# A change to a kernel

A Trainium2 kernel in Tile. Each change is traced through the code before it is run; then its result is given, and at the end why.

## The inputs

From the reference program:

~~~python
D_MODEL = 1024
BATCH = 1
SEQ = 512
DEPTH = 2
N_A = DEPTH // 2
N_B = DEPTH - N_A
DIFF_HEADS = 8
DIFF_HEAD_DIM = 64
DIFF_V_DIM = 2 * DIFF_HEAD_DIM
DIFF_QK_WIDTH = DIFF_HEADS * 2 * DIFF_HEAD_DIM
DIFF_V_WIDTH = DIFF_HEADS * DIFF_V_DIM
MLA_HEADS = 8
MLA_NOPE = 128
MLA_ROPE = 64
MLA_V = 128
Q_LORA = 384
KV_LORA = 256
D_FF = 4 * D_MODEL
ROPE_THETA = 10000.0
EPS = 1e-6
SUBLN_EPS = 1e-5
Q_BLOCK = 128
kernel_name = "yoco_diffattn_mla_hybrid"
_drawn_inputs = setup_inputs
def setup_inputs(seed: int = 0) -> dict:
    key = jax.random.key(seed)
    ks = jax.random.split(key, 24)
    return {
        "x": jax.random.normal(ks[0], (BATCH, SEQ, D_MODEL), jnp.float32),
        "attn_norm_g": _g(ks[1], (DEPTH, D_MODEL)),
        "w_qkv_a": _w(ks[2], (N_A, D_MODEL, 2 * DIFF_QK_WIDTH + DIFF_V_WIDTH), D_MODEL),
        "lambda_q1": 0.1 * jax.random.normal(ks[3], (N_A, DIFF_HEAD_DIM), jnp.float32),
        "lambda_k1": 0.1 * jax.random.normal(ks[4], (N_A, DIFF_HEAD_DIM), jnp.float32),
        "lambda_q2": 0.1 * jax.random.normal(ks[5], (N_A, DIFF_HEAD_DIM), jnp.float32),
        "lambda_k2": 0.1 * jax.random.normal(ks[6], (N_A, DIFF_HEAD_DIM), jnp.float32),
        "subln_g": _g(ks[7], (N_A, DIFF_V_DIM)),
        "w_o_a": _w(ks[8], (N_A, DIFF_V_WIDTH, D_MODEL), DIFF_V_WIDTH),
        "kv_in_norm_g": _g(ks[9], (D_MODEL,)),
        "w_dkv": _w(ks[10], (D_MODEL, KV_LORA + MLA_ROPE), D_MODEL),
        "kv_norm_g": _g(ks[11], (KV_LORA,)),
        "w_ukv": _w(ks[12], (KV_LORA, MLA_HEADS * (MLA_NOPE + MLA_V)), KV_LORA),
        "w_dq": _w(ks[13], (N_B, D_MODEL, Q_LORA), D_MODEL),
        "q_norm_g": _g(ks[14], (N_B, Q_LORA)),
        "w_uq": _w(ks[15], (N_B, Q_LORA, MLA_HEADS * (MLA_NOPE + MLA_ROPE)), Q_LORA),
        "w_o_b": _w(ks[16], (N_B, MLA_HEADS * MLA_V, D_MODEL), MLA_HEADS * MLA_V),
        "mlp_norm_g": _g(ks[17], (DEPTH, D_MODEL)),
        "w_up": _w(ks[18], (DEPTH, D_MODEL, D_FF), D_MODEL),
        "w_down": _w(ks[19], (DEPTH, D_FF, D_MODEL), D_FF),
        "final_norm_g": _g(ks[20], (D_MODEL,)),
    }
def setup_inputs(seed=0):
    import zlib
    import numpy as np
    out = dict(_drawn_inputs(seed))
    spreads = {}
    factors = {'lambda_q1': 2.863,
     'lambda_q2': 8.0,
     'subln_g': 3.788,
     'kv_in_norm_g': 8.0,
     'kv_norm_g': 8.0,
     'q_norm_g': 8.0,
     'mlp_norm_g': 2.678,
     'final_norm_g': 2.941}
    for name, (base, spread) in spreads.items():
        noise = np.random.default_rng([zlib.crc32(name.encode()), seed]).standard_normal(out[name].shape)
        drawn = base * np.exp(spread * noise) if base else spread * noise
        out[name] = __import__('jax').numpy.asarray(drawn.astype(out[name].dtype))
    for name, factor in factors.items():
        out[name] = (out[name] * factor).astype(out[name].dtype)
    return out
~~~

## The kernel

This version passes the check below.

~~~python
import math
from contextlib import ExitStack
import numpy as np
import concourse.bass as bass
import concourse.tile as tile
from concourse import mybir
from concourse._compat import with_exitstack
F32 = mybir.dt.float32
F32R = mybir.dt.float32r
AF = mybir.ActivationFunctionType
ALU = mybir.AluOpType
P = 128
T = 512
NT = T // P
D = 1024
KD = D // P
DFF = 4096
NH = 8
HD = 64
EPS = 1e-6
SUBLN_EPS = 1e-5
LAMBDA_INIT = 0.8 - 0.6 * math.exp(-0.3 * 0)
SCALE_A = HD ** -0.5
SCALE_B = (128 + 64) ** -0.5
MASKED = -1e30
KEY_RESTS = 3
G_ATTN_A, G_ATTN_B, G_MLP_A, G_MLP_B, G_KVIN, G_KV, G_Q, G_SUB = 0, 8, 16, 24, 32, 40, 42, 45
G_ROWS = 46
class Engines:
    class Ordered:
        def __init__(self, owner, engine):
            self.owner, self.engine = owner, engine
        def __getattr__(self, name):
            op = getattr(self.engine, name)
            if name == "dma_start" or not self.owner.kept:
                return op
            def call(*args, **kw):
                return self.owner.tc.keep_in_program_order(op(*args, **kw))
            return call
    def __init__(self, tc):
        self.tc, self.kept = tc, False
        self.sync = tc.nc.sync
        self.vector, self.scalar, self.tensor, self.gpsimd = (
            self.Ordered(self, e) for e in (tc.nc.vector, tc.nc.scalar, tc.nc.tensor, tc.nc.gpsimd))
class Weights:
    RAW, DEPTH = 4, 3
    def __init__(self, nc, pool, size):
        self.nc, self.pool, self.size = nc, pool, size
        self.specs, self.raws, self.parts = [], [], []
        self.taken = self.split = 0
        self.eng = nc.vector
    def add(self, name, shape, loads, beside=False, outs=None, eng=None):
        self.specs.append((name, shape, loads, beside, outs, eng or self.eng))
        return len(self.specs) - 1
    def tile(self, dt, name, tag, shape, bufs):
        n = shape[1] * shape[2]
        assert n <= self.size, (name, shape)
        t = self.pool.tile([P, self.size], dt, name=name, tag=tag, bufs=bufs)
        return t[:, :n].rearrange("p (a b) -> p a b", b=shape[2])
    def load(self, upto):
        while len(self.raws) < min(upto, len(self.specs)):
            name, shape, loads, *_ = self.specs[len(self.raws)]
            raw = self.tile(F32, name + "r", "raw", shape, self.RAW)
            for to, src in loads:
                self.nc.sync.dma_start(raw[to], src)
            self.raws.append(raw)
    def prep_h(self, upto):
        while len(self.parts) < min(upto, len(self.specs)):
            n = len(self.parts)
            self.load(n + 1)
            name, shape, _, beside, outs, eng = self.specs[n]
            h = self.tile(F32R, name + "h", "wh", (P, shape[1], shape[2] * (2 if beside else 1)), self.DEPTH)
            l = h if beside else self.tile(F32R, name + "l", "wl", shape, self.DEPTH)
            for d, v in outs or [(lambda t: t[:, :, :shape[2]], lambda t: t)]:
                self.nc.scalar.copy(d(h), v(self.raws[n]))
            self.parts.append((h, l))
    def prep(self, upto):
        self.prep_h(upto)
        while self.split < min(upto, len(self.specs)):
            n = self.split
            name, shape, _, beside, outs, eng = self.specs[n]
            h, l = self.parts[n]
            to = l[:, :, shape[2]:] if beside else l
            for d, v in outs or [(lambda t: t[:, :, :shape[2]], lambda t: t)]:
                eng.tensor_sub(d(to), v(self.raws[n]), d(h).bitcast(F32))
            self.raws[n] = None
            self.split += 1
            self.load(n + 1 + self.RAW)
    def get(self, n):
        assert n == self.taken, (n, self.taken, self.specs[n][0])
        self.taken += 1
        self.prep(n + 1)
        got, self.parts[n] = self.parts[n], None
        return got
    def ahead(self):
        self.prep(self.taken + 1)
class Filler:
    def __init__(self, jobs):
        self.gen = self.chain(jobs)
        self.left = sum(c for c, _ in jobs)
        self.debt = 0.0
    @staticmethod
    def chain(jobs):
        for _, job in jobs:
            yield from job()
    def pull(self, us):
        self.debt += us
        while self.debt > 0:
            c = next(self.gen, None)
            if c is None:
                self.left = self.debt = 0.0
                return
            self.debt -= c
            self.left -= c
    def drain(self):
        self.pull(1e9)
class Later:
    def __init__(self):
        self.now, self.count, self.due = 0.0, 0, []
    def add(self, us, fn):
        self.count += 1
        self.due.append((self.now + us, self.count, fn))
        self.due.sort(key=lambda d: d[:2])
    def spent(self, us):
        self.now += us
        while self.due and self.due[0][0] <= self.now:
            self.due.pop(0)[2]()
    def flush(self):
        while self.due:
            self.due.pop(0)[2]()
class Weave:
    def __init__(self, later):
        self.active, self.later, self.fill = [], later, None
    def tick(self, share, fill):
        n = max(1, len(self.active))
        for t in list(self.active):
            if next(t, StopIteration) is StopIteration:
                self.active.remove(t)
            else:
                fill.pull(share / n)
        if not self.active:
            fill.pull(share)
    def run(self, tasks, per, fill, marks):
        total, n = fill.left, 0
        self.fill = fill
        while n < len(tasks) * per or self.active:
            if n % per == 0 and n < len(tasks) * per:
                self.active.insert(0, tasks[n // per])
            (n0, us0), (n1, us1) = next(((p, q) for p, q in zip(marks, marks[1:]) if n < q[0]), (marks[-1],) * 2)
            target = us1 if n1 == n0 else us0 + (us1 - us0) * (n + 1 - n0) / (n1 - n0)
            self.tick(max(0.0, target - (total - fill.left)), fill)
            n += 1
        fill.drain()
    def need(self, there):
        while not there():
            if self.fill.left > 0:
                self.fill.pull(3 * PASS * 512)
            else:
                self.later.flush()
def side(jobs, task, every):
    fill = Filler(jobs)
    while next(task, StopIteration) is not StopIteration:
        fill.pull(every)
    fill.drain()
ALL = slice(None)
UNIT = 1152
PASS = 0.000422
POOL, DVE = (lambda nc: nc.gpsimd), (lambda nc: nc.vector)
SPACE = 0.5
OUT_US = (2.3, 2.6)
ROPE_US = (7, 9.0)
AT_TABLES = 3.5
AT_B = (6.5, 10.0)
AT_U = (19.0, 22.0)
AT_C = (29.0, 30.5)
ROPE_E = (POOL, POOL)
W_E = POOL
FIRST_E = (DVE, DVE, DVE, POOL, DVE, POOL)
FIRST_BE = (DVE, DVE, DVE, POOL)
LAT_E = (DVE, DVE)
KV_TAGS = ("tr", "s")
V0_TAGS = ("o", "s")
QR_TAG = "tr"
OP_TAGS = ("acc", "s", "acc", "s", "acc")
FIRST_A, FIRST_B = 8.0, 6.0
LAG_A = (2, 1, 2, 2)
LAG_B = (1, 1, 2, 2)
LAG_N = (2, 2, 4, 1)
MARKS_A = ((0, 8.0), (56, 104.0), (76, 128.0))
MARKS_B = ((0, 3.0), (24, 22.5), (36, 36.2), (48, 38.0), (70, 54.0))
ORDER_A = (1, 2, 4, 3, 9, 5, 10, 6, 11, 7)
@with_exitstack
def trunk(ctx: ExitStack, tc: tile.TileContext, io: dict, out: bass.AP):
    nc = Engines(tc)
    PSUM = bass.MemoryType.PSUM
    const = ctx.enter_context(tc.tile_pool(name="const", bufs=1))
    wp = ctx.enter_context(tc.tile_pool(name="wp", bufs=1))
    ap = ctx.enter_context(tc.tile_pool(name="ap", bufs=1))
    ps = ctx.enter_context(tc.tile_pool(name="ps", bufs=1, space=PSUM))
    NBIG = 43
    BANKS = {"acc": 3, "s": 2, "tr": 2, "o": 1}
    def big(name, dt=F32):
        return ap.tile([P, T], dt, name=name, tag="big", bufs=NBIG)
    def small(name, n=8):
        return ap.tile([P, n], F32, name=name, tag="small", bufs=48)
    def bank(name, tag):
        return ps.tile([P, T], F32, name=name, tag=tag, bufs=BANKS[tag])
    def xs_set(name):
        t = [[ap.tile([P, 4, T], F32R, name=f"{name}{n}{m}", tag="xs", bufs=4) for m in "hl"] for n in range(2)]
        return t, [tuple(t[c // 4][m][:, c % 4, :] for m in range(2)) for c in range(KD)]
    W = Weights(nc, wp, UNIT)
    later = Later()
    weave = Weave(later)
    def w_view(w, c0, n, k0, nk):
        return w.rearrange("(k p) m -> p k m", p=P)[:, k0:k0 + nk, c0:c0 + n]
    def w_unit(w, c0, n, k0, nk, name, **kw):
        return W.add(name, (P, nk, n), [((ALL,), w_view(w, c0, n, k0, nk))], **kw)
    def w_units(w, c0, n, name, k0=0, nk=KD, step=4):
        return [(w_unit(w, c0, n, k, min(step, k0 + nk - k), f"{name}_{k}"), k - k0, min(step, k0 + nk - k))
                for k in range(k0, k0 + nk, step)]
    def rsqrt_cols(dst, ms, eps, scale=None):
        n = ms.shape[1]
        e = small("rs_e", n)
        if scale is None:
            nc.vector.tensor_scalar_add(e, ms, eps)
        else:
            nc.vector.tensor_scalar(e, ms, scale, eps, op0=ALU.mult, op1=ALU.add)
        nc.gpsimd.tensor_tensor(dst, e, mhalf.to_broadcast([P, n]), op=ALU.pow)
    def transposes(dst, src_of, n=NT):
        for i in range(n):
            nc.tensor.transpose(dst[:, i * P:(i + 1) * P], src_of(i), ident)
    def row_wide(cols, name):
        wide = big(name + "_w")
        nc.vector.tensor_copy(wide.rearrange("p (i q) -> p i q", q=P),
                              cols.unsqueeze(2).to_broadcast([P, NT, P]))
        return wide
    def row_ps(wide, name):
        dst = bank(name + "_ps", "tr")
        transposes(dst, lambda i: wide[:, i * P:(i + 1) * P])
        return dst
    def split_into(h, l, src, scale=None):
        if scale is None:
            nc.scalar.copy(h, src)
            nc.vector.tensor_sub(l, src, h.bitcast(F32))
        else:
            nc.scalar.activation(h, src, AF.Copy, scale=scale)
            nc.vector.scalar_tensor_tensor(l, src, scale, h.bitcast(F32), op0=ALU.mult, op1=ALU.subtract)
    def split(src, name, scale=None):
        h, l = big(name + "h", F32R), big(name + "l", F32R)
        split_into(h, l, src, scale)
        return h, l
    def mm3(dst, a, b, start, stop):
        (ah, al), (bh, bl) = a, b
        nc.tensor.matmul(dst, ah, bh, start=start, stop=False)
        nc.tensor.matmul(dst, ah, bl, start=False, stop=False)
        nc.tensor.matmul(dst, al, bh, start=False, stop=stop)
        us = 3 * PASS * max(256, dst.shape[-1])
        later.spent(us)
        return us
    def sub(pair, *idx):
        return tuple(t[idx] for t in pair)
    def square_sum(src, accum, first, eng=POOL):
        if first:
            nc.scalar.activation(accum, src, AF.Square)
        else:
            sq = big("sq")
            nc.scalar.activation(sq, src, AF.Square)
            eng(nc).tensor_add(accum, accum, sq)
    def col_sums(src, dst, name):
        d = bank(name + "ps", "tr")
        for i in range(NT):
            nc.tensor.matmul(d[:, 2 * i:2 * i + 2], src[:, i * P:(i + 1) * P], ones[:, 0:2].bitcast(F32),
                             start=True, stop=True)
        nc.vector.tensor_copy(dst, d[:, 0:2 * NT:2])
    def project(units, xs, name, done, n_m=2):
        nk = sum(n for _, _, n in units)
        def job():
            dsts = [bank(f"{name}_{m}", "acc") for m in range(n_m)]
            for u, k0, n in units:
                w = W.get(u)
                for m in range(n_m):
                    for k in range(n):
                        yield mm3(dsts[m], sub(w, ALL, k, slice(m * P, (m + 1) * P)), xs[k0 + k],
                                  k0 + k == 0, k0 + k == nk - 1)
                        if m == k == 0:
                            W.ahead()
                    if k0 + n == nk:
                        done(m, dsts[m])
        return nk * n_m * 3 * PASS * T, job
    def values(units, wsel, xs, nk, rcol, got, name, tags=("acc", "acc")):
        def job(ws=None):
            if ws is None:
                ws = [(W.get(u), k0, n) for u, k0, n in units]
            for pr in range(2):
                vh, vl = big(f"{name}vh{pr}", F32R), big(f"{name}vl{pr}", F32R)
                dst = bank(f"{name}vps{pr}", tags[pr])
                for ii in range(2):
                    tok = slice((2 * pr + ii) * P, (2 * pr + ii + 1) * P)
                    for w, k0, n in ws:
                        for k in range(n):
                            yield mm3(dst[:, ii * 256:(ii + 1) * 256], sub(xs[k0 + k], ALL, tok),
                                      wsel(w, k), k0 + k == 0, k0 + k == nk - 1)
                for ii in range(2):
                    def part(ii=ii, dst=dst, vh=vh, vl=vl, pr=pr):
                        cols = slice(ii * 256, (ii + 1) * 256)
                        split_into(vh[:, cols], vl[:, cols], dst[:, cols],
                                   None if rcol is None else rcol[:, 2 * pr + ii:2 * pr + ii + 1])
                    later.add(ii * SPACE, part)
                later.add(SPACE, lambda vh=vh, vl=vl: got.append((vh, vl)))
                W.ahead()
        return nk * NT * 3 * PASS * 256, job
    def v_of(got):
        return lambda hh: lambda j: sub(got[j // 2], ALL, slice((j % 2) * 256 + hh * P, (j % 2) * 256 + (hh + 1) * P))
    def out_proj(w, heads, h0, n, finish, name, tags=("acc",)):
        step = 2
        units = [w_unit(w, m * P, step * P, h0, n, f"{name}w{h0}{m}") for m in range(0, KD, step)]
        def job():
            for at, u in enumerate(units):
                wu = W.get(u)
                for m in range(step):
                    c = step * at + m
                    dst = bank(f"{name}{h0}{c}", tags[c % len(tags)])
                    for k in range(n):
                        yield mm3(dst, sub(wu, ALL, k, slice(m * P, (m + 1) * P)), heads[h0 + k], k == 0, k == n - 1)
                        if m == k == 0:
                            W.ahead()
                    nc.vector.tensor_add(res[:, c, :], dst, res[:, c, :])
                    if finish is not None:
                        finish(c)
        return n * KD * 3 * PASS * T, job
    HALVES = (slice(0, HD), slice(HD, P))
    key_heads = [0]
    key_rests = [[const.tile([P, T], F32R, name=f"krest{n}{c}") for c in range(2)] for n in range(KEY_RESTS)]
    for pair in key_rests:
        for c in range(2):
            nc.gpsimd.memset(pair[c][HALVES[1 - c], :].bitcast(F32), 0.0)
    def stack_q(t, name):
        got = [big(f"{name}s{c}", F32R) for c in range(2)]
        def step(c):
            own, other, s = HALVES[c], HALVES[1 - c], got[c]
            nc.scalar.copy(s[own, :], t[own, :])
            nc.vector.tensor_sub(s[other, :], t[own, :], s[own, :].bitcast(F32))
        return got, [lambda: step(0), lambda: step(1)]
    def stack_k(t, name):
        got = [[big(f"{name}d{c}", F32R) for c in range(2)], key_rests[key_heads[0] % len(key_rests)]]
        key_heads[0] += 1
        def step(c):
            own, other = HALVES[c], HALVES[1 - c]
            s, rest = got[0][c], got[1][c]
            nc.scalar.copy(s[own, :], t[own, :])
            nc.scalar.copy(s[other, :], t[own, :])
            nc.vector.tensor_sub(rest[own, :], t[own, :], s[own, :].bitcast(F32))
        return got, [lambda: step(0), lambda: step(1)]
    def plain(t, name):
        h, l = big(name + "h", F32R), big(name + "l", F32R)
        return (h, l), [lambda: split_into(h, l, t)]
    def mm2(dst, q, k, rest, tok, n, start):
        nc.tensor.matmul(dst, q[:, tok], k[:, :n], start=start, stop=False)
        nc.tensor.matmul(dst, q[:, tok], rest[:, :n], start=False, stop=True)
        later.spent(2 * PASS * max(256, n))
    def rope(src, tabs, got, name, parts=plain):
        cosr, sinr = tabs
        t, sw = big(name + "t"), big(name + "sw")
        def swap(b):
            o = (b ^ 1) * 32
            nc.scalar.copy(sw[b * 32:(b + 1) * 32, :], src[o:o + 32, :])
        def turn():
            ROPE_E[0](nc).tensor_mul(sw, sw, sinr)
        for b in range(4):
            later.add(b * SPACE, lambda b=b: swap(b))
        later.add(SPACE, lambda: nc.vector.tensor_mul(t, src, cosr))
        later.add(4 * SPACE, turn)
        later.add(ROPE_US[0], lambda: ROPE_E[1](nc).tensor_add(t, t, sw))
        def done():
            pair, steps = parts(t, name)
            for n, step in enumerate(steps + [lambda: got.append(pair)]):
                later.add(min(n, len(steps) - 1) * SPACE, step)
        later.add(ROPE_US[1], done)
    def tables(rb, name):
        cosr, sinr = big(name + "c"), big(name + "s")
        nc.vector.tensor_mul(cosr, cos0, rb)
        nc.vector.tensor_mul(sinr, sin0, rb)
        return cosr, sinr
    def wait(ticks):
        for _ in range(ticks):
            yield
    def softmax_parts(s, i, scale, total, name):
        n = P * (i + 1)
        st = small(name + "st", 1)
        sm = big(name + "sm")
        nc.vector.tensor_tensor_reduce(
            sm[:, :n], s[:, :n], mask[:, T - n:], -scale, 3e38, ALU.add, ALU.min, st)
        nc.scalar.activation(sm[:, :n], sm[:, :n], AF.Exp, bias=st, scale=-1.0, accum_out=total)
        return sm
    class Head:
        def __init__(self, name, at, quarter, hh):
            self.name, self.at, self.quarter, self.hh = name, at, quarter, hh
            self.o = self.a = None
    def attend(hd, a, i, lag):
        name, gq, ii = hd.name, i // 2, i % 2
        if ii == 0:
            hd.a = [ap.tile([P, 4, 2 * P], F32R, name=f"{name}at{n}{gq}", tag=f"at{n}", bufs=2) for n in "hl"]
        ath, atl = hd.a
        tr = bank(f"{name}tr{i}", "tr")
        transposes(tr, lambda j: a[:, j * P:(j + 1) * P], i + 1)
        cols = (ALL, slice(0, i + 1), slice(ii * P, (ii + 1) * P))
        src = tr[:, :(i + 1) * P].rearrange("p (j q) -> p j q", q=P)
        nc.scalar.copy(ath[cols], src)
        nc.vector.tensor_sub(atl[cols], src, ath[cols].bitcast(F32))
        if ii == 0:
            return
        yield from wait(lag)
        if gq == 0:
            hd.o = bank(name + "o", "o")
        weave.need(lambda: len(hd.quarter.v) == 2)
        vs = hd.quarter.vs(hd.hh)
        for j in range(i + 1):
            lo = P if j == i else 0
            mm3(hd.o[:, gq * 2 * P + lo:(gq + 1) * 2 * P], vs(j), (ath[:, j, lo:], atl[:, j, lo:]), j == 0, j == i)
    def task_a(hd, i, heads):
        name, n, tok = hd.name, P * (i + 1), slice(i * P, (i + 1) * P)
        qt = hd.quarter
        weave.need(lambda: len(qt.qs) > hd.hh and len(qt.ks) > hd.hh)
        q, k = qt.qs[hd.hh], qt.ks[hd.hh]
        if i == 0:
            hd.z = small(name + "z", 4)
        z0, z1 = hd.z[:, i:i + 1], small(name + "z1", 1)
        got = []
        for c in range(2):
            s = bank(f"{name}s{i}{c}", "s")
            mm2(s[:, :n], q[c], k[0][c], k[1][c], tok, n, True)
            got.append(softmax_parts(s, i, SCALE_A, (z0, z1)[c], f"{name}{i}{c}"))
        yield from wait(LAG_A[1])
        p0, p1 = got
        f = small(name + "f", 1)
        nc.vector.reciprocal(f, z1)
        nc.vector.tensor_scalar(f, f, z0, nlam, op0=ALU.mult, op1=ALU.mult)
        nc.vector.scalar_tensor_tensor(p0[:, :n], p1[:, :n], f, p0[:, :n], op0=ALU.mult, op1=ALU.add)
        yield from wait(LAG_A[2])
        yield from attend(hd, p0, i, LAG_A[3])
        if i < NT - 1:
            return
        yield from wait(LAG_N[0])
        osb = big(name + "osb")
        nc.scalar.copy(osb, hd.o)
        yield from wait(LAG_N[1])
        otok = bank(name + "otok", "tr")
        transposes(otok, lambda j: osb[:, j * P:(j + 1) * P])
        ss, r = small(name + "ss", 4), small(name + "r", 4)
        junk = big(name + "junk")
        for j in range(NT):
            cols = slice(j * P, (j + 1) * P)
            nc.scalar.activation(junk[:, cols], otok[:, cols], AF.Square, accum_out=ss[:, j:j + 1])
        e = small(name + "e", 4)
        nc.vector.scalar_tensor_tensor(e, hd.z, SUBLN_EPS, hd.z, op0=ALU.mult, op1=ALU.mult)
        nc.vector.scalar_tensor_tensor(e, ss, 1.0 / P, e, op0=ALU.mult, op1=ALU.add)
        nc.gpsimd.tensor_tensor(r, e, mhalf.to_broadcast([P, 4]), op=ALU.pow)
        yield from wait(LAG_N[2])
        wide = row_wide(r, name + "rb")
        yield from wait(LAG_N[3])
        rbo = row_ps(wide, name + "rb")
        nc.vector.scalar_tensor_tensor(osb, osb, gsub, rbo, op0=ALU.mult, op1=ALU.mult)
        heads[hd.at] = split(osb, name + "on")
    def task_b(hd, i, heads):
        name, n, tok = hd.name, P * (i + 1), slice(i * P, (i + 1) * P)
        qt = hd.quarter
        weave.need(lambda: len(qt.qs) > hd.hh and len(qt.ks) > hd.hh and qt.qr and krs)
        s = bank(f"{name}s{i}", "s")
        mm3(s[:, :n], sub(qt.qs[hd.hh], ALL, tok), sub(qt.ks[hd.hh], ALL, slice(0, n)), True, False)
        mm2(s[:, :n], qt.qr[0][hd.hh], *krs[0], tok, n, False)
        tot, rcp = small(name + "tot", 1), small(name + "rc", 1)
        p = softmax_parts(s, i, SCALE_B, tot, f"{name}{i}")
        yield from wait(LAG_B[1])
        nc.vector.reciprocal(rcp, tot)
        nc.vector.tensor_scalar_mul(p[:, :n], p[:, :n], rcp)
        yield from wait(LAG_B[2])
        yield from attend(hd, p, i, LAG_B[3])
        if i == NT - 1:
            yield from wait(LAG_N[0])
            heads[hd.at] = split(hd.o, name + "on")
    w_qkv = io["w_qkv_a"].rearrange("o d m -> (o d) m")
    w_oa = io["w_o_a"].rearrange("o d m -> (o d) m")
    w_dkv, w_ukv = io["w_dkv"], io["w_ukv"]
    w_dq = io["w_dq"].rearrange("o d m -> (o d) m")
    w_uq = io["w_uq"].rearrange("o d m -> (o d) m")
    w_ob = io["w_o_b"].rearrange("o d m -> (o d) m")
    class Quarter:
        def __init__(self):
            self.qs, self.ks, self.v = [], [], []
            self.vs = v_of(self.v)
            self.qr = []
    xs_a, xs_m0, xs_q, xs_kv, xs_m1 = [], [], [], [], []
    rt, heads_a, heads_b = [], [None] * NH, [None] * NH
    r0 = small("r0", 4)
    def v_job(qt):
        return values(w_units(w_qkv, 2 * D + 256 * qt, 256, f"wv{qt}"), lambda w, k: sub(w, ALL, k),
                      xs_a, KD, r0, quarters_a[qt].v, f"va{qt}")
    def qk_jobs(h):
        q = quarters_a[h // 2]
        return [project(w_units(w_qkv, at + P * h, P, f"w{nm}{h}", step=KD), xs_a, f"{nm}{h}",
                        lambda m, dst, nm=nm, got=got, parts=parts: rope(dst, rt, got, f"{nm}{h}", parts), n_m=1)
                for at, nm, got, parts in ((0, "q", q.qs, stack_q), (D, "k", q.ks, stack_k))]
    def split_for(xm, gi, ssq):
        def finish(c):
            split_into(*xm[c], res[:, c, :], g(gi + c))
            square_sum(res[:, c, :], ssq[0], c == 0)
        return finish
    ssq_m0, ssq_b, ssq_m1 = [], [], []
    W.eng = W_E(nc)
    quarters_a = [Quarter() for _ in range(4)]
    first_a = [v_job(0)]
    first_a += qk_jobs(0)
    fill_a = []
    for n in ORDER_A:
        fill_a += qk_jobs(n) if n < NH else [v_job(n - NH)]
    for u, e in enumerate(FIRST_E):
        W.specs[u] = W.specs[u][:-1] + (e(nc),)
    fill_a.append(out_proj(w_oa, heads_a, 0, 4, None, "oa"))
    W.eng = nc.vector
    last_a = [out_proj(w_oa, heads_a, 4, 4, split_for(xs_m0, G_MLP_A, ssq_m0), "oa", OP_TAGS)]
    r2b = []
    def hidden(w_up, xs, half, hid, name):
        def done(m, dst):
            a = big(name + "a")
            nc.scalar.activation(a, dst, AF.Relu)
            nc.vector.tensor_mul(a, dst, a)
            hid.append(split(a, name + "h"))
        return [project(w_units(w_up, half * 2048 + mp * 256, 256, f"{name}u{half}{mp}"), xs, f"{name}u{half}{mp}", done)
                for mp in range(8)]
    def down_features(w_dn, hid, half, finish, name):
        def done(mp, m, dst):
            c = 2 * mp + m
            t = big(name + "t")
            nc.vector.tensor_mul(t, dst, r2b[0])
            (nc.gpsimd if half == 0 else nc.vector).tensor_add(res[:, c, :], res[:, c, :], t)
            if finish is not None:
                finish(c)
        return [project(w_units(w_dn, mp * 256, 256, f"{name}d{half}{mp}", k0=16 * half, nk=16), hid, f"{name}d{half}{mp}",
                        lambda m, dst, mp=mp: done(mp, m, dst)) for mp in range(4)]
    def finish_b(c):
        split_into(*xs_q[c], res[:, c, :], g(G_ATTN_B + c))
        xs_kv.append(split(res[:, c, :], f"xkv{c}", g(G_KVIN + c)))
        square_sum(res[:, c, :], ssq_b[0], c == 0)
    hid0 = [[], []]
    up0, down0 = [None, None], [None, None]
    for half in range(2):
        up0[half] = hidden(io["w_up"][0], xs_m0, half, hid0[half], "m0")
        down0[half] = down_features(io["w_down"][0], hid0[half], half, finish_b if half else None, "m0")
    us, cs, raw_u, raw_c = [], [], [], []
    ssq_u, ssq_c = [], []
    krs, tkq = [], {}
    def raw_latent(to, gains, ssq):
        def done(m, dst):
            t = big(f"lat{gains}{m}")
            nc.scalar.activation(t, dst, AF.Copy, scale=g(gains + m))
            to.append(t)
            square_sum(dst, ssq[0], m == 0, LAT_E[1])
        return done
    dq = project(w_units(w_dq, 0, 384, "wdq", step=3), xs_q, "dq", raw_latent(raw_u, G_Q, ssq_u), n_m=3)
    dkv = project(w_units(w_dkv, 0, 256, "wdkv"), xs_kv, "dkv", raw_latent(raw_c, G_KV, ssq_c))
    kr_u = w_unit(w_dkv, 256, HD, 0, KD, "wkr", beside=True)
    def kr_done(dst):
        lo, kr = big("krlo"), big("kr")
        nc.scalar.copy(lo[0:HD, :], dst[HD:P, :])
        nc.vector.tensor_add(kr[0:HD, :], dst[0:HD, :], lo[0:HD, :])
        nc.scalar.copy(kr[HD:P, :], kr[0:HD, :])
        rope(kr, tkq["k"], krs, "kr")
    def kr_job():
        w, _ = W.get(kr_u)
        dst = bank("kr_ps", "acc")
        for k in range(KD):
            xh, xl = xs_kv[k]
            if k:
                nc.tensor.matmul(dst[0:HD, :], w[:, k, 0:HD], xl, start=False, stop=False)
            nc.tensor.matmul(dst, w[:, k, :], xh, start=k == 0, stop=k == KD - 1)
            if k == 0:
                nc.tensor.matmul(dst[0:HD, :], w[:, k, 0:HD], xl, start=False, stop=False)
            later.spent(2 * PASS * T)
            yield 2 * PASS * T
            if k == 0:
                W.ahead()
        kr_done(dst)
    krj = (2 * KD * PASS * T, kr_job)
    def kvq_jobs(qt):
        q = Quarter()
        def pairs(w, k, at):
            return sub(w, ALL, k, slice(at, at + P))
        def heads_mul(kind, units, sel, xin, nk, got, nm):
            def job():
                w = W.get(units)
                for hh in range(2):
                    dst = bank(f"{nm}{qt}{hh}", KV_TAGS[hh % len(KV_TAGS)] if qt == 0 else "acc")
                    for k in range(nk):
                        yield mm3(dst, pairs(w, k, sel(hh)), xin[k], k == 0, k == nk - 1)
                    if hh == 0:
                        W.ahead()
                    got.append(split(dst, f"{nm}{qt}{hh}"))
                if kind == "q":
                    dst = bank(f"qr{qt}", QR_TAG if qt == 0 else "acc")
                    for k in range(nk):
                        yield mm3(dst, pairs(w, k, 2 * P), xin[k], k == 0, k == nk - 1)
                    rope(dst, (cos0, sin0), q.qr, f"qr{qt}", stack_q)
                else:
                    w4 = tuple(t.rearrange("p k (h m) -> p k h m", h=2) for t in w)
                    _, v = values(None, lambda w, k: sub(w, ALL, k, ALL, slice(P, 2 * P)), xin, nk, None, q.v, f"vb{qt}", V0_TAGS if qt == 0 else ("acc", "acc"))
                    yield from v([(w4, 0, nk)])
            return (2 * nk + (nk if kind == "q" else nk * 2)) * 3 * PASS * T, job
        outs = [
            (lambda t: t[:, :, 0:2 * P].rearrange("p k (h m) -> p k h m", h=2),
             lambda t: t.rearrange("p k (h m) -> p k h m", h=2)[:, :, :, 0:P]),
            (lambda t: t[:, :, 2 * P:3 * P].rearrange("p k (h m) -> p k h m", h=2),
             lambda t: t.rearrange("p k (h m) -> p k h m", h=2)[:, :, :, P:P + HD]),
        ]
        uq = w_unit(w_uq, 384 * qt, 384, 0, 3, f"wuq{qt}", outs=outs)
        ukv = w_unit(w_ukv, 512 * qt, 512, 0, 2, f"wukv{qt}")
        return q, [heads_mul("q", uq, lambda hh: hh * P, us, 3, q.qs, "qn"),
                   heads_mul("kv", ukv, lambda hh: hh * 2 * P, cs, 2, q.ks, "kn")]
    W.eng = W_E(nc)
    quarters_b, fill_b = [], []
    n_first_b = len(W.specs)
    q, first_b = kvq_jobs(0)
    quarters_b.append(q)
    for qt in range(3):
        q, js = kvq_jobs(qt + 1)
        quarters_b.append(q)
        fill_b += js
    for u, e in enumerate(FIRST_BE):
        W.specs[n_first_b + u] = W.specs[n_first_b + u][:-1] + (e(nc),)
    fill_b.append(out_proj(w_ob, heads_b, 0, 4, None, "ob"))
    W.eng = nc.vector
    last_b = [out_proj(w_ob, heads_b, 4, 4, split_for(xs_m1, G_MLP_B, ssq_m1), "ob", OP_TAGS)]
    hid1 = [[], []]
    r2c = small("r2c", 4)
    rtok = []
    fss = const.tile([P, NT, 2], F32, name="fss")
    fr = const.tile([P, NT], F32, name="fr")
    out_d = out.rearrange("o (i p) d -> (o i) p d", p=P)
    def down_tokens(w_dn, hid, half, fc, last):
        units = [(w_unit(w_dn, fc * T, T, 16 * half + k, 2, f"m1d{half}{fc}_{k}"), k) for k in range(0, 16, 2)]
        tags = ("s", "s", "tr", "tr") if (half + fc) % 2 else ("acc", "acc", "acc", "o")
        late = 2 if last else 0
        def job():
            dsts = [bank(f"m1d{half}{fc}{i}", t) for i, t in enumerate(tags)]
            def mul(i, w, k):
                for kk in range(2):
                    yield mm3(dsts[i], sub(hid[k + kk], ALL, slice(i * P, (i + 1) * P)), sub(w, ALL, kk),
                              k + kk == 0, k + kk == 15)
            for u, k in units[:8 - late]:
                w = W.get(u)
                for i in range(NT):
                    yield from mul(i, w, k)
                    if i == 1:
                        W.ahead()
                    if k == 14:
                        token_done(i, dsts[i], half, fc)
            ws = [(W.get(u), k) for u, k in units[8 - late:]]
            for i in range(NT if late else 0):
                for w, k in ws:
                    yield from mul(i, w, k)
                token_done(i, dsts[i], half, fc)
        return 16 * NT * 3 * PASS * T, job
    def token_done(i, dst, half, fc):
        t = rtok[i][fc]
        nc.vector.scalar_tensor_tensor(t, dst, r2c[:, i:i + 1], t, op0=ALU.mult, op1=ALU.add)
        if half == 0:
            return
        junk = big("fjunk")
        nc.scalar.activation(junk, t, AF.Square, accum_out=fss[:, i, fc:fc + 1])
        if fc == 0:
            nc.gpsimd.tensor_mul(t, t, gfin[:, :T])
            nc.vector.tensor_scalar(fss[:, i, 0:1], fss[:, i, 0:1], 1.0 / D, EPS, op0=ALU.mult, op1=ALU.add)
            return
        e, f = small("fe", 1), fr[:, i:i + 1]
        nc.vector.tensor_scalar(e, fss[:, i, 1:2], 1.0 / D, fss[:, i, 0:1], op0=ALU.mult, op1=ALU.add)
        nc.gpsimd.tensor_tensor(f, e, mhalf, op=ALU.pow)
        def out_first():
            o0 = rtok[i][0]
            nc.scalar.activation(o0, o0, AF.Copy, scale=f)
            nc.scalar.dma_start(out_d[i][:, :T], o0)
        def out_second():
            nc.vector.scalar_tensor_tensor(t, t, f, gfin[:, T:], op0=ALU.mult, op1=ALU.mult)
            nc.sync.dma_start(out_d[i][:, T:], t)
        later.add(OUT_US[0], out_first)
        later.add(OUT_US[1], out_second)
    up1, down1 = [None, None], [None, None]
    for half in range(2):
        up1[half] = hidden(io["w_up"][1], xs_m1, half, hid1[half], "m1")
        down1[half] = [down_tokens(io["w_down"][1], hid1[half], half, fc, half == 1 and fc == 1) for fc in range(2)]
    x_d = io["x"].rearrange("o (i p) d -> (o i) p d", p=P)
    xt = [[big(f"xt{i}{n}") for n in range(2)] for i in range(NT)]
    def load_x(i, eng):
        for n in range(2):
            eng.dma_start(xt[i][n], x_d[i][:, n * T:(n + 1) * T])
    ident = const.tile([P, P], F32, name="ident")
    gcol = const.tile([P, G_ROWS], F32, name="gcol")
    cos0 = const.tile([P, T], F32, name="cos0")
    sin0 = const.tile([P, T], F32, name="sin0")
    mask = const.tile([P, T], F32, name="mask")
    lam4 = const.tile([P, 4, HD], F32, name="lam4")
    gfin = const.tile([P, D], F32, name="gfin")
    def gain_rows(to, *names):
        at = 0
        for name, n in names:
            src = io[name]
            if len(src.shape) == 2:
                src = src.rearrange("l d -> (l d)")
            nc.sync.dma_start(to[at:at + n, :], src.rearrange("(r p) -> r p", p=P))
            at += n
    def gain_cols(rows, n, at):
        gps = bank(f"gps{at}", "o")
        nc.tensor.transpose(gps[:, :n], rows, ident[:n, :n])
        nc.scalar.copy(gcol[:, at:at + n], gps[:, :n])
    def g(i):
        return gcol[:, i:i + 1]
    grow_attn = const.tile([16, P], F32, name="grow_attn")
    grow_rest = const.tile([G_ROWS - 16, P], F32, name="grow_rest")
    nc.scalar.dma_start(ident, io["c_ident"])
    gain_rows(grow_attn, ("attn_norm_g", 16))
    load_x(0, nc.sync)
    W.load(1)
    load_x(1, nc.sync)
    W.load(2)
    for i in range(2, NT):
        load_x(i, nc.sync)
    W.load(4)
    gain_rows(grow_rest, ("mlp_norm_g", 16), ("kv_in_norm_g", 8), ("kv_norm_g", 2), ("q_norm_g", 3), ("subln_g", 1))
    nc.sync.dma_start(cos0, io["c_cos"])
    nc.sync.dma_start(sin0, io["c_sin"])
    nc.sync.dma_start(mask, io["c_mask"])
    for n, name in enumerate(("lambda_q1", "lambda_k1", "lambda_q2", "lambda_k2")):
        nc.sync.dma_start(lam4[:, n, :], io[name].broadcast_to([P, HD]))
    nc.sync.dma_start(gfin, io["final_norm_g"].rearrange("(o d) -> o d", o=1).broadcast_to([P, D]))
    mhalf = const.tile([P, 1], F32, name="mhalf")
    nc.kept = True
    nc.vector.memset(mhalf, -0.5)
    ones = const.tile([P, P], F32R, name="ones")
    nc.vector.memset(ones.bitcast(F32), 1.0)
    lexp = const.tile([P, 2], F32, name="lexp")
    nc.scalar.activation(lexp[:, 0:1], mhalf, AF.Exp)
    gain_cols(grow_attn, 16, G_ATTN_A)
    res = const.tile([P, KD, T], F32, name="res")
    xa, pairs_a = xs_set("xa")
    xs_a += pairs_a
    ss0 = small("ss0", 8)
    def turn_x(i):
        tok = slice(i * P, (i + 1) * P)
        trs = [bank(f"xT{i}{n}", "s" if i % 2 else "tr") for n in range(2)]
        for n in range(2):
            transposes(trs[n], lambda c: xt[i][n][:, c * P:(c + 1) * P])
        yield
        tr4 = [t.rearrange("p (c q) -> p c q", q=P) for t in trs]
        x4 = [big(f"x32{i}{n}").rearrange("p (c q) -> p c q", q=P) for n in range(2)]
        for n in range(2):
            gains = gcol[:, G_ATTN_A + 4 * n:G_ATTN_A + 4 * n + 4]
            nc.vector.tensor_mul(x4[n], tr4[n], gains.unsqueeze(2).to_broadcast([P, 4, P]))
        if i == 0:
            W.prep_h(1)
        else:
            nc.vector.tensor_copy(res[:, 0:4, tok], tr4[0])
        for n in range(2):
            nc.scalar.copy(xa[n][0][:, :, tok], x4[n])
        if i == 0:
            W.prep(1)
        for n, eng in enumerate((nc.gpsimd, nc.vector) if i == 0 else (nc.vector, nc.gpsimd)):
            h, l = xa[n]
            eng.tensor_sub(l[:, :, tok], x4[n], h[:, :, tok].bitcast(F32))
        if i == 0:
            nc.vector.tensor_copy(res[:, 0:4, tok], tr4[0])
            W.prep(2)
        nc.scalar.copy(res[:, 4:8, tok], tr4[1])
        yield
    def sum_x(i):
        junk = big(f"junk{i}")
        for n in range(2):
            nc.scalar.activation(junk, xt[i][n], AF.Square, accum_out=ss0[:, 2 * i + n:2 * i + n + 1])
        if i % 2:
            ms = small("ms0", 2)
            nc.vector.tensor_add(ms, ss0[:, 2 * i - 2:2 * i + 2:2], ss0[:, 2 * i - 1:2 * i + 2:2])
            rsqrt_cols(r0[:, i - 1:i + 1], ms, EPS, 1.0 / D)
    fill = Filler(first_a)
    v_tile = first_a[0][0] / NT
    turns = [turn_x(i) for i in range(NT)]
    for i in (0, 0, 1, 1):
        next(turns[i])
    fill.pull(0.5 * v_tile)
    next(turns[2])
    fill.pull(0.5 * v_tile)
    next(turns[3])
    next(turns[2])
    next(turns[3])
    W.prep(3)
    sum_x(0)
    sum_x(1)
    fill.pull(v_tile)
    sum_x(2)
    sum_x(3)
    fill.pull(v_tile)
    gain_cols(grow_rest, G_ROWS - 16, 16)
    wide = row_wide(r0, "rb0")
    lprod = const.tile([P, 2, HD], F32, name="lprod")
    lsum = const.tile([P, 2], F32, name="lsum")
    nc.vector.tensor_mul(lprod, lam4[:, 0::2, :], lam4[:, 1::2, :])
    nc.vector.reduce_sum(lsum, lprod, axis=mybir.AxisListType.X)
    nc.scalar.activation(lexp, lsum, AF.Exp)
    nlam = const.tile([P, 1], F32, name="nlam")
    nc.vector.tensor_sub(nlam, lexp[:, 1:2], lexp[:, 0:1])
    nc.vector.tensor_scalar_add(nlam, nlam, -LAMBDA_INIT)
    gsub = const.tile([P, 1], F32, name="gsub")
    nc.vector.tensor_scalar_mul(gsub, g(G_SUB), 1.0 - LAMBDA_INIT)
    fill.pull(v_tile)
    nc.kept = False
    fill.pull(AT_TABLES)
    rt += tables(row_ps(wide, "rb0"), "ta")
    fill.drain()
    tasks = [task_a(hd, i, heads_a) for hd in (Head(f"a{h}", h, quarters_a[h // 2], h % 2) for h in range(NH))
             for i in range(NT)]
    fill = Filler(fill_a)
    fill.pull(FIRST_A)
    weave.run(tasks, LAG_A[0], fill, MARKS_A)
    _, pairs_m = xs_set("xm")
    xs_m0 += pairs_m
    ssq_m0.append(big("ssq_m0"))
    Filler(last_a).drain()
    def mlp_scale(ssq, r2, name):
        ssc, r = small(name + "ssc", 4), small(name + "r", 4)
        col_sums(ssq, ssc, name + "cs")
        rsqrt_cols(r, ssc, EPS, 1.0 / D)
        nc.vector.tensor_mul(r2, r, r)
        yield
    def scale0():
        yield
        pair = split(ssq_m0[0], "m0cs")
        yield
        sums = bank("m0sums", "tr")
        for n, part in enumerate(pair):
            nc.tensor.matmul(sums, ones, part, start=n == 0, stop=n == 1)
        t = big("m0r2b")
        nc.vector.tensor_scalar(t, sums, 1.0 / D, EPS, op0=ALU.mult, op1=ALU.add)
        nc.vector.reciprocal(t, t)
        r2b.append(t)
    side(up0[0], scale0(), 10.0)
    Filler(down0[0] + up0[1]).drain()
    _, pairs_q = xs_set("xq")
    xs_q += pairs_q
    ssq_b.append(big("ssq_b"))
    Filler(down0[1]).drain()
    rB, r2B = small("rB", 4), small("r2B", 4)
    ssq_u.append(big("ssq_u"))
    ssq_c.append(big("ssq_c"))
    def scale_b():
        s = small("bssc", 4)
        col_sums(ssq_b[0], s, "csb")
        rsqrt_cols(rB, s, EPS, 1.0 / D)
        nc.vector.tensor_mul(r2B, rB, rB)
        w = row_wide(rB, "rbB")
        yield
        tkq["k"] = tables(row_ps(w, "rbB"), "tk")
    def latent(raw, to, ssq, n, name):
        t, r = small(name + "s", 4), small(name + "r", 4)
        col_sums(ssq[0], t, name + "cs")
        nc.vector.tensor_mul(t, t, r2B)
        rsqrt_cols(r, t, EPS, 1.0 / n)
        nc.vector.tensor_mul(r, r, rB)
        w = row_wide(r, name + "rb")
        yield
        row = big(name + "rbs")
        nc.scalar.copy(row, row_ps(w, name + "rb"))
        for m, x in enumerate(raw):
            LAT_E[0](nc).tensor_mul(x, x, row)
            to.append(split(x, f"{name}{m}"))
    def stages(gen, *at):
        for us in at:
            later.add(us, lambda: next(gen, None))
    stages(scale_b(), *AT_B)
    stages(latent(raw_u, us, ssq_u, 384, "lq"), *AT_U)
    stages(latent(raw_c, cs, ssq_c, 256, "lc"), *AT_C)
    Filler([dq, dkv, krj] + first_b).drain()
    tasks = [task_b(hd, i, heads_b) for hd in (Head(f"b{h}", h, quarters_b[h // 2], h % 2) for h in range(NH))
             for i in range(NT)]
    fill = Filler(fill_b)
    fill.pull(FIRST_B)
    weave.run(tasks, LAG_B[0], fill, MARKS_B)
    _, pairs_m = xs_set("xn")
    xs_m1 += pairs_m
    ssq_m1.append(big("ssq_m1"))
    Filler(last_b).drain()
    def scale1():
        yield
        yield from mlp_scale(ssq_m1[0], r2c, "m1")
        for i in range(NT):
            rtok.append([big(f"rt{i}{n}") for n in range(2)])
            for n in range(2):
                tr = bank(f"rT{i}{n}", "tr")
                transposes(tr, lambda c: res[:, 4 * n + c, i * P:(i + 1) * P])
                nc.scalar.copy(rtok[i][n], tr)
                yield
    side(up1[0], scale1(), 4.0)
    Filler(down1[0] + up1[1] + down1[1][:1]).drain()
    nc.kept = True
    Filler(down1[1][1:]).drain()
    later.flush()
_INS = [
    "x", "attn_norm_g", "w_qkv_a", "lambda_q1", "lambda_k1", "lambda_q2", "lambda_k2", "subln_g", "w_o_a",
    "kv_in_norm_g", "w_dkv", "kv_norm_g", "w_ukv", "w_dq", "q_norm_g", "w_uq", "w_o_b",
    "mlp_norm_g", "w_up", "w_down", "final_norm_g",
]
def _constants():
    f = np.float32
    pos = np.arange(T, dtype=f)
    inv = (f(10000.0) ** (-np.arange(0, HD, 2, dtype=f) / f(HD))).astype(f)
    ang = (pos[:, None] * inv[None, :]).astype(f)
    cos, sin = np.cos(ang).astype(f).T, np.sin(ang).astype(f).T
    mask = np.zeros((P, T), f)
    mask[:, T - P:] = np.where(np.arange(P)[None, :] <= np.arange(P)[:, None], f(0), f(MASKED))
    return {
        "c_ident": np.eye(P, dtype=f),
        "c_cos": np.ascontiguousarray(np.concatenate([cos] * 4)),
        "c_sin": np.ascontiguousarray(np.concatenate([-sin, sin] * 2)),
        "c_mask": mask,
    }
def kernel(**inputs):
    import concourse.bacc as bacc
    from concourse.bass_utils import run_bass_kernel_spmd
    nc = bacc.Bacc("TRN2", target_bir_lowering=False, num_devices=1, dynamic_dma_scratch_size=1024)
    arrays, io = {}, {}
    given = {n: np.ascontiguousarray(inputs[n]) for n in _INS}
    given.update(_constants())
    for name, a in given.items():
        arrays[f"in_{name}"] = a
        io[name] = nc.dram_tensor(f"in_{name}", a.shape, mybir.dt.from_np(a.dtype), kind="ExternalInput").ap()
    out = nc.dram_tensor("out", (1, T, D), F32, kind="ExternalOutput").ap()
    with tile.TileContext(nc) as tc:
        trunk(tc, io, out)
    r = run_bass_kernel_spmd(nc, [arrays], core_ids=[0])
    return r.results[0]["out"]
~~~

## The check

Each version is built for the chip and then run in the instruction-level simulator with its race detector on. The run must end, and the outputs must be finite and agree with the reference within bounds. A version can fail by a data race, a semaphore race, a deadlock, NaN or inf, wrong values, a read of memory that it has not written, or a refusal by the build. The simulator fills memory that was never written with NaN and refuses most reads of bytes that still belong to an earlier tile. Tile gives a tile its slot at its first write; tiles of one tag take their slots in the order in which the code first writes them, while other ready work may be reordered; a deadlock over slots is found when the kernel is built.

## Change 1, to the kernel above

~~~diff
--- before.py
+++ after.py
@@ -23,7 +23,7 @@
 SCALE_A = HD ** -0.5
 SCALE_B = (128 + 64) ** -0.5
 MASKED = -1e30
-KEY_RESTS = 3
+KEY_RESTS = 4
 G_ATTN_A, G_ATTN_B, G_MLP_A, G_MLP_B, G_KVIN, G_KV, G_Q, G_SUB = 0, 8, 16, 24, 32, 40, 42, 45
 G_ROWS = 46
 class Engines:
@@ -245,8 +245,8 @@
         else:
             nc.scalar.activation(h, src, AF.Copy, scale=scale)
             nc.vector.scalar_tensor_tensor(l, src, scale, h.bitcast(F32), op0=ALU.mult, op1=ALU.subtract)
-    def split(src, name, scale=None):
-        h, l = big(name + "h", F32R), big(name + "l", F32R)
+    def split(src, name, scale=None, tiles=None):
+        h, l = tiles or (big(name + "h", F32R), big(name + "l", F32R))
         split_into(h, l, src, scale)
         return h, l
     def mm3(dst, a, b, start, stop):
@@ -329,7 +329,7 @@
                         finish(c)
         return n * KD * 3 * PASS * T, job
     HALVES = (slice(0, HD), slice(HD, P))
-    key_heads = [0]
+    key_heads, keys_read = [], set()
     key_rests = [[const.tile([P, T], F32R, name=f"krest{n}{c}") for c in range(2)] for n in range(KEY_RESTS)]
     for pair in key_rests:
         for c in range(2):
@@ -342,8 +342,10 @@
             nc.vector.tensor_sub(s[other, :], t[own, :], s[own, :].bitcast(F32))
         return got, [lambda: step(0), lambda: step(1)]
     def stack_k(t, name):
-        got = [[big(f"{name}d{c}", F32R) for c in range(2)], key_rests[key_heads[0] % len(key_rests)]]
-        key_heads[0] += 1
+        at, old = len(key_heads), key_heads[-len(key_rests):]
+        assert at < len(key_rests) or old[0] in keys_read, "the slot's last keys are still to be read"
+        got = [[big(f"{name}d{c}", F32R) for c in range(2)], key_rests[at % len(key_rests)]]
+        key_heads.append(int(name[1:]))
         def step(c):
             own, other = HALVES[c], HALVES[1 - c]
             s, rest = got[0][c], got[1][c]
@@ -430,6 +432,8 @@
             s = bank(f"{name}s{i}{c}", "s")
             mm2(s[:, :n], q[c], k[0][c], k[1][c], tok, n, True)
             got.append(softmax_parts(s, i, SCALE_A, (z0, z1)[c], f"{name}{i}{c}"))
+        if i == NT - 1:
+            keys_read.add(hd.at)
         yield from wait(LAG_A[1])
         p0, p1 = got
         f = small(name + "f", 1)
@@ -524,7 +528,7 @@
             a = big(name + "a")
             nc.scalar.activation(a, dst, AF.Relu)
             nc.vector.tensor_mul(a, dst, a)
-            hid.append(split(a, name + "h"))
+            hid.append(split(a, name + "h", tiles=key_rests[len(hid)] if len(hid) < len(key_rests) else None))
         return [project(w_units(w_up, half * 2048 + mp * 256, 256, f"{name}u{half}{mp}"), xs, f"{name}u{half}{mp}", done)
                 for mp in range(8)]
     def down_features(w_dn, hid, half, finish, name):
@@ -547,6 +551,7 @@
         up0[half] = hidden(io["w_up"][0], xs_m0, half, hid0[half], "m0")
         down0[half] = down_features(io["w_down"][0], hid0[half], half, finish_b if half else None, "m0")
     us, cs, raw_u, raw_c = [], [], [], []
+    spare_pairs = list(key_rests)
     ssq_u, ssq_c = [], []
     krs, tkq = [], {}
     def raw_latent(to, gains, ssq):
@@ -667,7 +672,7 @@
         junk = big("fjunk")
         nc.scalar.activation(junk, t, AF.Square, accum_out=fss[:, i, fc:fc + 1])
         if fc == 0:
-            nc.gpsimd.tensor_mul(t, t, gfin[:, :T])
+            nc.gpsimd.tensor_mul(t, t, gfin[0][:, :T])
             nc.vector.tensor_scalar(fss[:, i, 0:1], fss[:, i, 0:1], 1.0 / D, EPS, op0=ALU.mult, op1=ALU.add)
             return
         e, f = small("fe", 1), fr[:, i:i + 1]
@@ -678,7 +683,7 @@
             nc.scalar.activation(o0, o0, AF.Copy, scale=f)
             nc.scalar.dma_start(out_d[i][:, :T], o0)
         def out_second():
-            nc.vector.scalar_tensor_tensor(t, t, f, gfin[:, T:], op0=ALU.mult, op1=ALU.mult)
+            nc.vector.scalar_tensor_tensor(t, t, f, gfin[0][:, T:], op0=ALU.mult, op1=ALU.mult)
             nc.sync.dma_start(out_d[i][:, T:], t)
         later.add(OUT_US[0], out_first)
         later.add(OUT_US[1], out_second)
@@ -697,7 +702,7 @@
     sin0 = const.tile([P, T], F32, name="sin0")
     mask = const.tile([P, T], F32, name="mask")
     lam4 = const.tile([P, 4, HD], F32, name="lam4")
-    gfin = const.tile([P, D], F32, name="gfin")
+    gfin = []
     def gain_rows(to, *names):
         at = 0
         for name, n in names:
@@ -729,7 +734,6 @@
     nc.sync.dma_start(mask, io["c_mask"])
     for n, name in enumerate(("lambda_q1", "lambda_k1", "lambda_q2", "lambda_k2")):
         nc.sync.dma_start(lam4[:, n, :], io[name].broadcast_to([P, HD]))
-    nc.sync.dma_start(gfin, io["final_norm_g"].rearrange("(o d) -> o d", o=1).broadcast_to([P, D]))
     mhalf = const.tile([P, 1], F32, name="mhalf")
     nc.kept = True
     nc.vector.memset(mhalf, -0.5)
@@ -867,7 +871,7 @@
         nc.scalar.copy(row, row_ps(w, name + "rb"))
         for m, x in enumerate(raw):
             LAT_E[0](nc).tensor_mul(x, x, row)
-            to.append(split(x, f"{name}{m}"))
+            to.append(split(x, f"{name}{m}", tiles=spare_pairs.pop(0) if spare_pairs else None))
     def stages(gen, *at):
         for us in at:
             later.add(us, lambda: next(gen, None))
@@ -895,6 +899,8 @@
                 nc.scalar.copy(rtok[i][n], tr)
                 yield
     side(up1[0], scale1(), 4.0)
+    gfin.append(ap.tile([P, D], F32, name="gfin", tag="atl", bufs=2))
+    nc.sync.dma_start(gfin[0], io["final_norm_g"].rearrange("(o d) -> o d", o=1).broadcast_to([P, D]))
     Filler(down1[0] + up1[1] + down1[1][:1]).drain()
     nc.kept = True
     Filler(down1[1][1:]).drain()
~~~

### Trace

1. The hunks, in diff order.
   - `KEY_RESTS` 3 to 4: one more `[P, T]` F32R pair in `const`.
   - `split` takes `tiles`, replacing two `big` tiles.
   - `key_heads` becomes a list of head numbers, `keys_read` a set; `stack_k` asserts on slot reuse.
   - `task_a` adds `hd.at` to `keys_read` at i = 3.
   - `hidden` puts entries 0 to 3 of each `hid` into `key_rests`.
   - `spare_pairs` is a list copy of the pairs; `latent` pops from it for `us` and `cs`.
   - `gfin` becomes a list, read as `gfin[0]`; the const tile and its early DMA go.
   - `gfin` is now a tile of tag `atl`, loaded on sync after `side(up1[0], ...)`.

2. Space. The new pair is 2 x 512 x 4 = 4096 bytes per partition. The removed const `gfin` was 1024 x 4 = 4096. `at` tiles are 4 x 256 x 4 = 4096 bytes, and the new `gfin` needs 4096, so the `atl` slots do not grow. The tag spelling agrees: `tag=f"at{n}"` for n in "hl" gives `ath` and `atl`, both with bufs=2. `NBIG` stays 43. The net growth is 0 bytes.

3. Can the new assert fire? Key order follows `first_a` and `ORDER_A = (1, 2, 4, 3, 9, 5, 10, 6, 11, 7)`: heads 0, 1, 2, 4, 3, 5, 6, 7, the numbers 9 to 11 being value jobs. `int(name[1:])` receives "k0" to "k7", since `stack_k` is passed only by `qk_jobs` and `rope` hands it that name; "kr" uses `plain` and "qr" uses `stack_q`. Slots are 0,1,2,3,0,1,2,3.
   - First trips: at = 0..3 pass on `at < len(key_rests)`.
   - at = 4 (head 3): `old[0]` is head 0.
   - at = 5 (head 5): head 1. at = 6 (head 6): head 2. at = 7 (head 7): head 4.

4. Are those heads in `keys_read` by then? With three slots, the verified kernel overwrote head 0's rest at at = 3, head 1's at at = 4, head 2's at at = 5 and head 4's at at = 6. Tile derives dependencies from traced order, so right values there required the last `mm2` of each displaced head to be traced before that write. The diff changes neither `later.spent` amounts, fillers nor marks, so the tracing schedule is the same. Each assert now asks for the head needed one key earlier. `keys_read.add(hd.at)` comes right after the i = 3 score loop, before the yield. A `stack_k` fired inside the last `later.spent` of that loop could precede the add, but the needed head was already displaced a whole key projection before. The assert holds on every trip.

5. Do zero halves survive while needed? `pair[c][HALVES[1 - c], :]` is zeroed for all four pairs, since the loop runs over `key_rests`. `stack_k` writes only `rest[own, :]`. Full-tile overwrites begin in `hidden`, when `Filler(last_a)` has drained and every `task_a` has been traced. No `stack_k` follows. The zero halves are not read again: phase B takes its rest from `krs`, which `plain` builds in `big` tiles.

6. Does `hid0` reuse clobber live values? `len(hid)` is evaluated before the append, so `hid0[0]` entries 0, 1, 2, 3 take pairs 0 to 3, entry 4 goes to `big`, and entry 15 also to `big`. `hid0[1]` restarts at pair 0. The filler is `down0[0] + up0[1]`, and `chain` finishes each job before the next. The four `down0[0]` jobs trace all reads of `hid0[0]` (k 0 to 15) before the first `done` of `up0[1]`. The scalar copy into pair 0 is thus a write after traced reads of the same const tile, which Tile orders by semaphore. `hid0[1]` is read in `down0[1]`, which drains before `latent`.

7. `latent` pops: `raw_u` has three entries, so `us` takes pairs 0, 1, 2; `raw_c` has two, so `cs[0]` takes pair 3 and `cs[1]` finds an empty list and uses `big`. The stage times AT_U (19, 22) and AT_C (29, 30.5) keep that order, and even the other order would hand out distinct pairs. Could an up1 write hit live `us`? Readers are the `kvq_jobs`, in `first_b` and `fill_b`; `weave.run` ends with `fill.drain()`, then `last_b` drains, then `up1[0]` starts. Closed. `spare_pairs = list(key_rests)` is a shallow copy, so the pops leave `key_rests` at four entries for `hidden`.

8. `hid1`: `up1[0]` writes pairs 0 to 3, both `down1[0]` jobs read them, and only then `up1[1]` rewrites them. `down_tokens` slices `sub(hid[k + kk], ALL, ...)`; `split` unpacks the two-element list and returns a tuple, so `mm3` gets F32R operands of the same shape. The pair being a non-empty list makes `tiles or (...)` choose it.

9. Engine legality: `split_into` writes `h` from ScalarE and `l` from VectorE, both in SBUF, starting at partition 0 over 128 partitions; const tiles are as legal as `big` tiles. Each h is written in full before its l and before any matmul, so no NaN or stale half remains.

10. `gfin`: who writes it before the first read? Reads sit in `token_done` behind `if half == 0: return`. Half 1 jobs are `down1[1]`, traced after `gfin.append` and the DMA. `[P, D]` is filled entirely by the broadcast DMA, and `[:, :T]` and `[:, T:]` stay inside 1024. GpSimd and VectorE reads depend on that DMA through Tile; its completion semaphore is what the Trainium skill ("DMA: Bandwidth & Descriptors") requires to know data landed.

11. Can its slot wait hang the sync queue? `atl` slots belonged to `attend` tiles whose last matmuls are in phase B. Those precede `last_b` and `up1[0]`, and need no weight queued after the `gfin` DMA. No `atl` tile follows, and gfin keeps its slot until the last `out_second`. The latest `ath` tiles are a separate tag.

12. Does `big` rotation suffer? The change only removes `big` tiles: eight per hid list, up to eight of the ten for `us` and `cs`. The remaining tiles keep their order, and fewer are long-lived, so no new slot wait appears. The `kept` regions alter only compute order; the gfin DMA falls outside both.

13. Weighing. No fault was met. The riskiest new access is the full overwrite of `key_rests` by `up0[1]` and `up1[1]` while the down jobs of the other half read them; `Filler.chain` running `down[0]` wholly before `up[1]`, with tracked dependencies, closes it. The assert is closed by the three-slot schedule being stricter. The forecast is a pass.

Verdict before the run: it passes the check (chance of passing: 93 in 100).

### Result

The version passed the check. It also gave the right result on a Trainium2 chip.

## Why change 1 passed

A near version deadlocked:

~~~text
DeadlockException: Deadlock detected!
Tile xkv3l_5080 (needed by I-5082, InstTensorScalarPtr from kernel.py::247) is waiting for a slot of tag 'big' of pool 'ap' (bufs=41); all of that tag's slots are held by m0hh_4236, m0hh_4255, m0hh_4312, m0hh_4331, m0hh_4388, m0hh_4407, m0hh_4464, m0hh_4483, m0hh_4540, m0hh_4559, m0hh_4616, m0hh_4635, m0hh_4692, m0hh_4711, m0hh_4768, m0hh_4787, m0hl_4237, m0hl_4256, m0hl_4313, m0hl_4332, m0hl_4389, m0hl_4408, m0hl_4465, m0hl_4484, m0hl_4541, m0hl_4560, m0hl_4617, m0hl_4636, m0hl_4693, m0hl_4712, m0hl_4769, m0hl_4788, m0r2b_3202, ssq_b_4795, xkv0h_4911, xkv0l_4912, xkv1h_4933, xkv1l_4934, xkv2h [cut]
[cut]
~~~

From that version to this one (the hunks that bear on the fault; 6 others are left out):

~~~diff
--- before.py
+++ after.py
@@ -198,5 +198,5 @@
     ap = ctx.enter_context(tc.tile_pool(name="ap", bufs=1))
     ps = ctx.enter_context(tc.tile_pool(name="ps", bufs=1, space=PSUM))
-    NBIG = 41
+    NBIG = 43
     BANKS = {"acc": 3, "s": 2, "tr": 2, "o": 1}
     def big(name, dt=F32):
@@ -529,5 +529,5 @@
             nc.scalar.activation(a, dst, AF.Relu)
             nc.vector.tensor_mul(a, dst, a)
-            hid.append(split(a, name + "h"))
+            hid.append(split(a, name + "h", tiles=key_rests[len(hid)] if len(hid) < len(key_rests) else None))
         return [project(w_units(w_up, half * 2048 + mp * 256, 256, f"{name}u{half}{mp}"), xs, f"{name}u{half}{mp}", done)
                 for mp in range(8)]
~~~

The tightest place is tag `big` during `down0[1]`. All of `hid0[1]` is still to be read while `finish_b` adds long-lived `xkv` tiles.

In the near version the 32 `m0hh`/`m0hl` tiles, `m0r2b`, `ssq_b` and `xkv0h` to `xkv3h` (7 tiles) make 41, the whole of `bufs=41`, so `xkv3l` is refused. The list is cut after `xkv2h`, so the last entries are inferred.

The likely cycle goes through PSUM. The hidden tiles free only in the fourth down job. Its second `acc` bank, of 3, needs the c = 4 `tensor_mul(t, dst, r2b[0])` to release one. That `t` comes after `xkv3l` in tag order.

The demand up to that `t` is 32 + 2 + 8 + 1 = 43. The kernel before the change has `NBIG = 43` and just fits. After it, `tiles=key_rests[len(hid)] if len(hid) < len(key_rests) else None` takes four pairs out of `big`, giving 24 + 2 + 8 + 1 = 35 of 43.

The rule is the message's: a tile whose tag has no free slot waits for a release. The near version with only one of the two differences, 43 slots or `tiles=`, was not run.

The trace in hindsight. The forecast was right. Step 12 decides the slot question: "The change only removes `big` tiles". It holds against the diff, but it was argued by comparison, without counting the live set. The count is 43 of 43 before the change and 35 of 43 after, at the c = 4 `t`. Steps 6 to 8 close the price of that relief, the reuse of `key_rests`, through the job order of `chain` and the order in which the fillers drain. Steps 3 and 4 recount correctly: the assert asks for heads 0, 1, 2, 4 at keys 4 to 7. The pass settles the assert and the `atl` slot for `gfin` at the build and the `latent` pairs in the simulator, and the chip run gave the right result too.

To carry over. When a change moves long-lived tiles between a rotating tag and fixed buffers, count the live tiles of that tag where one stage's inputs are still held while its outputs pile up, including the temporary that frees the next PSUM bank. Then check that the fixed buffer's previous readers are all traced before the new write.
